# A change to a kernel

A Trainium2 kernel in raw Bass. Each change is traced through the code before it is run; then its result is given, and at the end why.

## The inputs

From the reference program:

~~~python
D_MODEL = 1024
BATCH = 1
SEQ = 256
DEPTH = 2
DEC_BATCH = 1
DEC_SEQ = 64
PAST_LEN = 256
CHUNK = 64
MLA_HEADS = 8
Q_RANK = 256
KV_RANK = 256
NOPE_DIM = 64
ROPE_DIM = 32
V_DIM = 64
ROPE_THETA = 10000.0
Q_BLOCK = 128
ATTN_SCALE = (NOPE_DIM + ROPE_DIM) ** -0.5
MLSTM_HEADS = 4
MLSTM_DH = 128
MLSTM_WIDTH = MLSTM_HEADS * MLSTM_DH
GMLP_GROUPS = 4
GMLP_DG = 128
GMLP_WIDTH = GMLP_GROUPS * GMLP_DG
GMLP_CHUNK = 128
BRANCH_WIDTH = 512
N_BRANCH = 3
N_EXPERTS = 16
N_GROUPS = 4
EXPERTS_PER_GROUP = N_EXPERTS // N_GROUPS
TOP_K = 2
D_EXPERT = 256
D_SHARED = 256
DN_ALPHA = (2 * DEPTH) ** 0.25
DN_BETA = (8 * DEPTH) ** -0.25
EPS = 1e-5
IN_SIZES = (Q_RANK, KV_RANK, ROPE_DIM, MLSTM_WIDTH, MLSTM_WIDTH, MLSTM_WIDTH,
            MLSTM_HEADS, MLSTM_HEADS, MLSTM_WIDTH, GMLP_WIDTH, GMLP_WIDTH, N_BRANCH * D_MODEL)
D_IN = sum(IN_SIZES)
FGATE_OFF = sum(IN_SIZES[:7])
kernel_name = 'streaming_hybrid_mla_mlstm_gmlp_moe'
~~~

The reference program's inputs, by name, type and shape:

~~~text
x_prompt: float32 [1, 256, 1024]
x_sample: float32 [1, 64, 1024]
cache_mla_ckv: float32 [2, 1, 256, 256]
cache_mla_krope: float32 [2, 1, 256, 32]
state_mlstm_c: float32 [2, 1, 4, 128, 128]
state_mlstm_n: float32 [2, 1, 4, 128]
state_mlstm_m: float32 [2, 1, 4]
w_in: float32 [2, 1024, 6696]
b_in: float32 [2, 6696]
q_norm_g: float32 [2, 256]
kv_norm_g: float32 [2, 256]
w_uq: float32 [2, 256, 768]
w_ukv: float32 [2, 256, 1024]
gmlp_ln_g: float32 [2, 512]
gmlp_ln_b: float32 [2, 512]
gmlp_ws: float32 [2, 4, 128, 128]
gmlp_bs: float32 [2, 4, 128]
w_branch: float32 [2, 3, 512, 1024]
w_out: float32 [2, 1024, 1024]
ln1_g: float32 [2, 1024]
ln1_b: float32 [2, 1024]
router_w: float32 [1024, 16]
router_b: float32 [16]
moe_w_gate: float32 [2, 16, 1024, 256]
moe_w_up: float32 [2, 16, 1024, 256]
moe_w_down: float32 [2, 16, 256, 1024]
shared_w_gate: float32 [2, 1024, 256]
shared_w_up: float32 [2, 1024, 256]
shared_w_down: float32 [2, 256, 1024]
ln2_g: float32 [2, 1024]
ln2_b: float32 [2, 1024]
~~~

## The kernel

This version passes the check below. Parts that the changes do not touch are left out, as marked.

~~~python
from contextlib import ExitStack
import concourse.bass as bass
import numpy as np
from concourse import mybir
F32, F16 = mybir.dt.float32, mybir.dt.float16
ALU = mybir.AluOpType
ACT = mybir.ActivationFunctionType
AXX = mybir.AxisListType.X
P = 128
DM, L = 1024, 2
TP, TS, PAST = 256, 64, 256
T = TP + TS
KD = DM // P
HEADS, NOPE, ROPE, VD, RANK = 8, 64, 32, 64, 256
MH, DH, CH = 4, 128, 64
NCH = T // CH
GW = 512
EXPERTS, GROUPS, PER_GROUP, DE = 16, 4, 4, 256
ALPHA = (2 * L) ** 0.25
EPS = 1e-5
ATT_SCALE = (NOPE + ROPE) ** -0.5
KSCALE = DH ** -0.5
NEG = -1e30
MROW = NOPE + ROPE
KATT = MROW + 2
KEYS = PAST + T
KH = KEYS // 2
WS = 64.0
XS = 4.0
UN = 1.0 / (WS * XS)
GS = 1024.0
CAP = P
H0 = 2 * T
SLOTS = 4
LEAD = 3
RAW = 8
BLK = 8 * P
FRONT = 9
# ... lines 39 to 41 left out
O0 = B0 + 12
# ... lines 43 to 45 left out
NB = D1 + EXPERTS + 1
assert D1 + EXPERTS + 1 == NB
def slot(l, n):
    return (l * NB + n) % SLOTS
C_FRONT, C_MLSTM, C_GATE = 0, 6, 22
C_QG, C_KVG, C_L1G, C_L1B, C_L2G, C_L2B, NPAR = 46, 48, 50, 58, 66, 74, 82
TILES = [(0, P), (P, P), (2 * P, TS)]
class Signal:
    def __init__(self, ctx, nc, name, per, before=0):
        self.sem, self.per, self.before = ctx.enter_context(nc.semaphore(name)), per, before
    def value(self, layer, n):
        return layer * self.per + (n + self.before)
def build_trunk(nc, d):
    with ExitStack() as ctx:
        def sb(name, shape, dt=F32):
            return ctx.enter_context(nc.sbuf_tensor(name, shape, dt))
        def sig(name, per, before=0):
            return Signal(ctx, nc, name, per, before)
        w32 = sb("w32", [P, RAW, BLK])
        whi = sb("whi", [P, SLOTS, BLK], F16)
        wlo = sb("wlo", [P, SLOTS, BLK], F16)
# ... lines 67 to 69 left out
        acc = sb("acc", [P, KD * T])
# ... lines 71 to 80 left out
        HEND = H0 + 2 * EXPERTS * CAP
# ... lines 82 to 94 left out
        mhi = arena_b[:, 0:4 * T].bitcast(F16).rearrange("p (n t) -> p n t", t=T)
        mlo = arena_b[:, 4 * T:8 * T].bitcast(F16).rearrange("p (n t) -> p n t", t=T)
# ... lines 97 to 186 left out
        bank = [ctx.enter_context(nc.psum_tensor(f"bank{i}", [P, 512], F32)) for i in range(8)]
# ... lines 188 to 198 left out
        blk_done = sig("blk_done", NB)
# ... lines 200 to 202 left out
        z_ev = sig("z_ev", 53)
# ... lines 204 to 252 left out
        m_used = sig("m_used", 24, 4)
        m_hi = sig("m_hi", KD)
        m_lo = sig("m_lo", KD)
        acc_pre = sig("acc_pre", 2)
        y_done = sig("y_done", 2 * KD)
        y_sq = sig("y_sq", 2 * KD)
        y_sum = sig("y_sum", 2)
# ... lines 260 to 271 left out
        g_tr = sig("g_tr", 1)
        g_hi = sig("g_hi", 1)
        g_lo = sig("g_lo", 1)
        gm_set = sig("gm_set", 1)
        pos_ps = sig("pos_ps", 1)
        oh_set = sig("oh_set", 1)
        most_set = sig("most_set", 1)
        xt_ps = sig("xt_ps", 12)
        xt_ev = sig("xt_ev", 12)
        gt_h = sig("gt_h", 1)
        gt_l = sig("gt_l", 1)
        xg_ps = sig("xg_ps", 20)
        xg_ev = sig("xg_ev", 20)
        ot_ps = sig("ot_ps", GROUPS)
        ot_ev = sig("ot_ev", GROUPS, 1)
        yg_hi = sig("yg_hi", 2 * GROUPS)
        yg_lo = sig("yg_lo", 2 * GROUPS, 2)
        e_tanh = sig("e_tanh", EXPERTS)
        e_free = sig("e_free", EXPERTS, 2)
        e_prod = sig("e_prod", EXPERTS, 2)
        e_hi = sig("e_hi", EXPERTS)
        e_lo = sig("e_lo", EXPERTS)
        sums = sig("sums", 8)
        gb_ps = sig("gb_ps", EXPERTS)
        u_tanh = sig("u_tanh", 2 * (EXPERTS + 1))
        u_free = sig("u_free", 2 * (EXPERTS + 1))
        u_prod = sig("u_prod", 2 * (EXPERTS + 1))
        u_hi = sig("u_hi", 2 * (EXPERTS + 1))
        u_lo = sig("u_lo", 2 * (EXPERTS + 1))
        N_CONST = 13
        block = ctx.enter_context(nc.Block())
        @block.sync
        def _(sp):
            H = KD // 2 * T
            sp.dma_start(xT[:, 0:H], d["x"][:, 0:H]).then_inc(x_in.sem, 16)
            sp.dma_start(xT[:, H:KD * T], d["x"][:, H:KD * T]).then_inc(x_in2.sem, 16)
            def load(n):
                sp.dma_start(w32[:, n % RAW, :], d["w"][n * P:(n + 1) * P, :]
                             ).then_inc(loaded[n % RAW].sem, 16)
            for n in range(SLOTS):
                load(n)
                if n == 0:
                    sp.dma_start(par[:, :], d["par"]).then_inc(par_in.sem, 16)
            for dst, name in ((ident[:, :], "ident"), (mmask[:, :], "mmask"),
                              (scan_keep[:, :], "scan_keep"), (mats16[:, :, :], "mats16"),
                              (slot_no[:, :], "slot_no"),
                              (m_init[:, :], "m_init"),
                              (cosT[:, :], "cos"), (sinT[:, :], "sin"),
                              (rw[:, :, :], "rw"), (exp_sel[:, :], "exp_sel"),
                              (rank4[:, :, :], "rank4"), (rank16[:, :, :], "rank16")):
                sp.dma_start(dst, d[name]).then_inc(consts_in.sem, 16)
            sp.dma_start(rb[:, :, :].rearrange("p a e -> p (a e)"),
                         d["rb"].partition_broadcast(P)).then_inc(consts_in.sem, 16)
            def front_out(l):
                sp.wait_ge(c_hi.sem, c_hi.value(l, 3))
                sp.dma_start(d["ckv"][bass.ds(l * P, P), :],
                             kv_out[:, :, :].rearrange("p k t -> p (k t)")).then_inc(stored.sem, 16)
                sp.wait_ge(kr_done.sem, kr_done.value(l, 1))
                sp.dma_start(d["kr_out"][bass.ds(l * ROPE, ROPE), :], kr[:, PAST:KEYS]
                             ).then_inc(stored.sem, 16)
                sp.wait_ge(r_arg.sem, r_arg.value(l, 1))
                sp.dma_start(d["m_out"][bass.ds(l * MH, MH), :], m_at[:, :]).then_inc(stored.sem, 16)
            def key_rows(l):
                sp.wait_ge(c_lo.sem, c_lo.value(l, 3))
                sp.dma_start(k_att[NOPE:MROW, :, :], kr.unsqueeze(1).broadcast_to([ROPE, 4, KEYS])
                             ).then_inc(att_rows.sem, 16)
                sp.dma_start(k_att[MROW:KATT, :, :],
                             d["att_mask"][:, T:T + KEYS].unsqueeze(1).broadcast_to([2, 4, KEYS])
                             ).then_inc(att_rows.sem, 16)
            def query_rows(l):
                sp.wait_ge(num_ps.sem, num_ps.value(l, MH))
                sp.dma_start(q_att[MROW:KATT, :, :],
                             d["att_mask"][:, 0:T].unsqueeze(1).broadcast_to([2, 4, T])
                             ).then_inc(att_rows.sem, 16)
# ... lines 346 to 362 left out
            for n in range(SLOTS, L * NB):
                if n >= RAW:
                    sp.wait_ge(lo_done.sem, n - RAW + 1)
                load(n)
                if n % NB == U0 and n < NB * (L - 1):
                    layer_load(n // NB + 1)
                if n % NB == M0 + RAW + 2:
# ... lines 370 to 380 left out
        def _(pool):
            nc.gpsimd.memset(ones[:, :], 1.0).then_inc(consts_set.sem, 1)
            nc.gpsimd.memset(ones_dm[:, :], 1.0 / DM).then_inc(consts_set.sem, 1)
            nc.gpsimd.memset(eps_col[:, :], EPS).then_inc(consts_set.sem, 1)
            nc.gpsimd.memset(m_at[:, :], 0.0).then_inc(consts_set.sem, 1)
            nc.gpsimd.memset(stat[:, :, :], 1.0).then_inc(consts_set.sem, 1)
            nc.gpsimd.memset(gm16[:, :, :], 0.0).then_inc(consts_set.sem, 1)
            for first in (num_ps, att_done, dc_ps, h_done, g_done, s_ps, sp_ps, o_lo, t_sb, stored,
                          m_used, yg_lo, e_free, e_prod, ot_ev):
                pool.sem_inc(first.sem, first.before)
        N_SET = 6
        @block.scalar
        def _(act):
            A = nc.scalar.activation
            def hi_at(l, n):
                n += l * NB
                if n < L * NB:
                    act.wait_ge(loaded[n % RAW].sem, 16 * (n // RAW + 1))
                    if n >= SLOTS:
                        act.wait_ge(blk_done.sem, n + 1 - SLOTS)
                    A(whi[:, n % SLOTS, :], w32[:, n % RAW, :], ACT.Copy, scale=WS
                      ).then_inc(hi_done.sem, 1)
# ... lines 403 to 417 left out
            def square(l, k, c):
                act.wait_ge(y_done.sem, y_done.value(l, KD * k + c + 1))
                if c >= 4:
                    act.wait_ge(sq_sum.sem, sq_sum.value(l, (KD - 1) * k + max(1, c - 4)))
                A(ysq[:, c % 4, :], acc[:, c * T:(c + 1) * T], ACT.Square).then_inc(y_sq.sem, 1)
            act.wait_ge(x_in.sem, 16)
            for c in range(KD):
# ... lines 425 to 431 left out
            for l in range(0, L):
                def hi_lead(g):
                    hi_at(l, g + LEAD)
# ... lines 435 to 517 left out
                for h in range(0, MH):
                    g0 = h * MPER + M0
                    def evac(step, dst, func, par_t, col, scale=UN):
                        act.wait_ge(blk_done.sem, blk_done.value(l, g0 + (step + 1)))
                        A(dst, bank[(M0 + step) % 4][:, 0:T], func, scale=scale,
                          bias=par_t[:, bass.ds(col, 1)]).then_inc(z_ev.sem, 1)
                    def hi_m(step):
                        hi_at(l, g0 + (step + LEAD))
# ... lines 526 to 567 left out
                    def hi_a(step):
                        hi_at(l, g0 + (step + LEAD))
# ... lines 570 to 584 left out
                    def gate_tanh(j):
                        act.wait_ge(blk_done.sem, blk_done.value(l, g0 + (3 + j)))
                        A(gates[:, bass.ds((hf * 6 + (12 + j)) * T, T)],
                          bank[j % 4][:, 0:T], ACT.Tanh, scale=UN / 2,
                          bias=par_h[:, bass.ds(hf * 6 + (C_GATE + 12 + j), 1)]).then_inc(z_ev.sem, 1)
# ... lines 590 to 616 left out
                    def out_hi(p):
                        act.wait_ge(o_ps.sem, o_ps.value(l, hf * 6 + (3 * p + 3)))
                        A(br_hi[:, bass.ds((hf * 2 + p) * T, T)], bank[7][:, 0:T], ACT.Copy,
                          scale=XS).then_inc(o_hi.sem, 1)
# ... lines 621 to 635 left out
                for c in range(KD):
                    act.wait_ge(m_used.sem, m_used.value(l, 17 + c))
                    A(mhi[:, c, :], acc[:, c * T:(c + 1) * T], ACT.Copy, scale=UN * XS / 2
                      ).then_inc(m_hi.sem, 1)
                act.wait_ge(m_lo.sem, m_lo.value(l, KD))
                if l:
                    act.wait_ge(x_res.sem, x_res.value(l - 1, 1))
                A(acc[:, :], xT[:, :], ACT.Copy, scale=ALPHA).then_inc(acc_pre.sem, 1)
                act.wait_ge(stored.sem, stored.value(l, 16 * (4 + 2 * MH)))
                A(rw_hi[:, :, :], rw[:, :, :], ACT.Copy, scale=WS).then_inc(rw_h.sem, 1)
# ... lines 646 to 650 left out
                UPB = [(U0 + j) % 4 for j in range(4)]
                UE = 2 * (EXPERTS + 1)
                def x_tokens(j):
                    for n in range(3 * j, 3 * j + 3):
                        act.wait_ge(xt_ps.sem, xt_ps.value(l, n + 1))
                        A(x_tok[:, n * 512:(n + 1) * 512], bank[4 + n % 3][:, :], ACT.Copy
                          ).then_inc(xt_ev.sem, 1)
# ... lines 658 to 663 left out
                def shared_tanh(f):
                    act.wait_ge(blk_done.sem, blk_done.value(l, U0 + 2 * f + 1))
                    A(ht[:, :], bank[UPB[2 * f]][:, 0:T], ACT.Tanh, scale=UN / 2).then_inc(u_tanh.sem, 1)
                def shared_hi(f):
                    act.wait_ge(u_prod.sem, u_prod.value(l, f + 1))
                    A(hhi[:, f * T:(f + 1) * T], h2[:, :], ACT.Copy, scale=UN * UN * XS / 2
                      ).then_inc(u_hi.sem, 1)
# ... lines 671 to 679 left out
                def gates_hi():
                    act.wait_ge(g_sel.sem, g_sel.value(l, 1))
                    A(gt_hi[:, :, :], rt[:, 7], ACT.Copy, scale=GS).then_inc(gt_h.sem, 1)
                act.wait_ge(most_set.sem, most_set.value(l, 1))
                def expert_hi(e, W, h0):
                    g0 = e * 4 + (U0 + 4)
                    for f in range(2):
# ... lines 687 to 694 left out
                        A(hhi[:, bass.ds((e * 2 + f) * W + h0, W)], h2[:, 0:W], ACT.Copy,
                          scale=UN * UN * XS / (2 * GS)).then_inc(u_hi.sem, 1)
                fits = act.value_load(most_i[0:1, 0:1]) < CAP + 1
                with act.If(fits):
# ... lines 699 to 711 left out
                    for gg in range(0, GROUPS // 2):
                        for g2 in range(2):
                            act.wait_ge(ot_ps.sem, ot_ps.value(l, gg * 2 + (g2 + 1)))
                            A(slot_tok[:, bass.ds((gg * 2 + g2) * T, T)], bank[7][:, 0:T], ACT.Copy,
                              scale=1 / (UN * XS)).then_inc(ot_ev.sem, 1)
                            for qq in range(0, 2):
                                for e2 in range(2):
                                    e = gg * 8 + qq * 2 + (4 * g2 + e2)
                                    g0 = e * 4 + (U0 + 4)
                                    def hi_e(j):
                                        hi_at(l, g0 + (j + LEAD))
# ... lines 723 to 726 left out
                                    A(ht[:, 0:2 * CAP], bank[UPB[2 * e2]][:, 0:2 * CAP], ACT.Tanh,
                                      scale=UN / 2).then_inc(e_tanh.sem, 1)
                                    hi_e(3)
                                    act.wait_ge(xg_ps.sem, xg_ps.value(l, e + 5))
# ... lines 731 to 735 left out
                                    A(hhi[:, bass.ds(e * (2 * CAP) + H0, 2 * CAP)], h2[:, 0:2 * CAP],
                                      ACT.Copy, scale=UN * UN * XS / (2 * GS)).then_inc(e_hi.sem, 1)
                    def group_out(g, g2, hf):
                        act.wait_ge(blk_done.sem, blk_done.value(l, g * 4 + ((D0, D1)[hf] + 5)))
                        A(y_hi[:, bass.ds(g * 512, 512)], bank[(4, 2)[hf] + g2][:, :], ACT.Copy,
                          scale=UN * XS).then_inc(yg_hi.sem, 1)
                    for gg in range(0, GROUPS // 2):
                        for g2 in range(2):
# ... lines 744 to 794 left out
        def _(dve):
            V = nc.vector
            def lo_at(l, n):
                n += l * NB
                if n < L * NB:
                    dve.wait_ge(hi_done.sem, n + 1)
                    V.scalar_tensor_tensor(wlo[:, n % SLOTS, :], w32[:, n % RAW, :], WS,
                                           whi[:, n % SLOTS, :], ALU.mult, ALU.subtract
                                           ).then_inc(lo_done.sem, 1)
            def ln_vector(l, k, gain, bias):
                last = l == L - 1 and k == 1
                par_g = par_c if last else par_x
                dve.wait_ge(ln_musq.sem, ln_musq.value(l, k + 1))
                V.tensor_tensor(var[:, 0, :], bank[5 + 2 * k][:, 0:T], mu[:, 1, :], ALU.subtract)
                dve.drain()
                V.tensor_scalar(var[:, 0, :], var[:, 0, :], 0.0, None, ALU.max).then_inc(ln_var.sem, 1)
                V.tensor_copy(mu[:, 0, :], bank[4 + 2 * k][:, 0:T])
                dve.drain()
                def centred(c):
                    V.tensor_tensor(acc[:, c * T:(c + 1) * T], acc[:, c * T:(c + 1) * T], mu[:, 0, :],
                                    ALU.subtract)
                def scaled(c):
                    V.scalar_tensor_tensor(xT[:, c * T:(c + 1) * T], acc[:, c * T:(c + 1) * T],
                                           par_g[:, gain + c:gain + c + 1], ln_r[:, :], ALU.mult, ALU.mult
                                           ).then_inc(ln_t.sem, 1)
                def split(c):
                    dve.wait_ge(x_hi.sem, x_hi.value(l, KD * k + c + 1))
                    V.scalar_tensor_tensor(xlo[:, c, :], xT[:, c * T:(c + 1) * T],
                                           par_x[:, bias + c:bias + c + 1], xhi[:, c, :],
                                           ALU.add, ALU.subtract).then_inc(x_split.sem, 1)
                for c in range(5):
                    centred(c)
                dve.drain()
                dve.wait_ge(ln_std.sem, ln_std.value(l, k + 1))
                scaled(0)
                scaled(1)
                for c in range(2, 5):
                    scaled(c)
                    centred(c + 3)
                dve.drain()
                for c in range(5, KD):
                    scaled(c)
                if not last:
                    for c in range(KD):
                        split(c)
            def residual(l, k, c, b):
                V.scalar_tensor_tensor(acc[:, c * T:(c + 1) * T], bank[b][:, 0:T], UN,
                                       acc[:, c * T:(c + 1) * T], ALU.mult, ALU.add
                                       ).then_inc(y_done.sem, 1)
                if c:
                    dve.drain()
                    a = V.tensor_tensor(var[:, 0, :], acc[:, 0:T] if c == 1 else var[:, 0, :],
                                        acc[:, c * T:(c + 1) * T], ALU.add)
                if c == KD - 1:
                    a.then_inc(y_sum.sem, 1)
                if c > 1:
                    add_square(l, k, c - 1)
                if c == KD - 1:
                    add_square(l, k, c)
            def add_square(l, k, c):
                dve.wait_ge(y_sq.sem, y_sq.value(l, KD * k + c + 1))
                dve.drain()
                V.tensor_tensor(var[:, 1, :], ysq[:, 0, :] if c == 1 else var[:, 1, :], ysq[:, c % 4, :],
                                ALU.add).then_inc(sq_sum.sem, 1)
            for c in range(KD):
                dve.wait_ge(x_hi.sem, c + 1)
                V.scalar_tensor_tensor(xlo[:, c, :], xT[:, c * T:(c + 1) * T], XS, xhi[:, c, :],
                                       ALU.mult, ALU.subtract).then_inc(x_split.sem, 1)
            for n in range(LEAD + 1):
                lo_at(0, n)
            dve.wait_ge(consts_set.sem, N_SET)
            for l in range(0, L):
                def lo_lead(g):
                    n = g + LEAD
                    lo_at(l, n)
                lo_lead(1)
                dve.wait_ge(z_ev.sem, z_ev.value(l, 1))
# ... lines 872 to 898 left out
                for c in range(NCH):
                    s = c if c < 4 else 5
                    e = (c + 1) * CH - 1
                    dve.drain()
# ... lines 903 to 912 left out
                def chunks(ap):
                    return ap.rearrange("p (c t) -> p c t", t=CH)
                V.tensor_tensor(chunks(r_x[:, 1, 0:TP]), chunks(r_x[:, 0, 0:TP]), m_p, ALU.add)
                V.tensor_scalar(r_x[:, 1, TP:T], r_x[:, 0, TP:T], m_at[:, 5:6], None, ALU.add)
# ... lines 917 to 927 left out
                def tok_out(b, dst2, dst1, row, last):
                    V.scalar_tensor_tensor(dst2, bank[b][:, 0:2 * P].rearrange("p (i n) -> p i n", i=2),
                                           UN, row.unsqueeze(1).broadcast_to([P, 2, P]), ALU.mult,
                                           ALU.add)
                    V.scalar_tensor_tensor(dst1, bank[b][0:TS, 2 * P:3 * P], UN, row[0:TS, :],
                                           ALU.mult, ALU.add).then_inc(last.sem, 1)
                for i in range(4):
# ... lines 935 to 973 left out
                    def lo_m(step):
                        lo_at(l, g0 + (step + LEAD))
# ... lines 976 to 1007 left out
                    def decay(c):
                        return mrow_i[:, bass.ds(h * T + (c * CH + CH - 1), 1)]
# ... lines 1010 to 1080 left out
                for hf in range(0, 2):
                    g0 = hf * APER + A0
                    def lo_a(step):
                        lo_at(l, g0 + (step + LEAD))
                    dve.wait_ge(s_ps.sem, s_ps.value(l, hf * 6))
                    dve.wait_ge(blk_done.sem, blk_done.value(l, g0 + 1))
                    V.scalar_tensor_tensor(qr_t[:, 0, :], bank[6][:, 0:T], UN, cosT[:, :], ALU.mult,
                                           ALU.mult)
                    V.scalar_tensor_tensor(qr_t[:, 1, :], bank[7][:, 0:T], UN, sinT[:, :], ALU.mult,
                                           ALU.mult)
                    dve.drain()
# ... lines 1092 to 1099 left out
                    for j in range(2):
                        V.tensor_scalar(v_kv[:, 2 * j:2 * j + 2, :], bank[4 + j][:, :].rearrange(
                            "p (i n) -> p i n", i=2), UN, None, ALU.mult)
                    V.tensor_scalar(v_kv[0:TS, 4, :], bank[6][0:TS, 0:2 * P], UN, None, ALU.mult
                                    ).then_inc(v_ev.sem, 1)
                    def out_lo(p):
                        dve.wait_ge(o_hi.sem, o_hi.value(l, hf * 2 + (p + 1)))
                        V.scalar_tensor_tensor(br_lo[:, bass.ds((hf * 2 + p) * T, T)],
                                               bank[7][:, 0:T], XS,
                                               br_hi[:, bass.ds((hf * 2 + p) * T, T)], ALU.mult,
                                               ALU.subtract).then_inc(o_lo.sem, 1)
                    for j in range(6):
# ... lines 1112 to 1116 left out
                        dve.wait_ge(s_ps.sem, s_ps.value(l, u + 1))
                        w = 2 if j % 3 < 2 else 1
                        if w == 2:
                            V.tensor_reduce(sm[:, 0:1], b[:, 0:P], AXX, ALU.max)
                            V.tensor_reduce(sm[:, 1:2], b[:, P:3 * P], AXX, ALU.max)
                        else:
                            V.tensor_reduce(sm[:, 0:1], b[:, 0:T], AXX, ALU.max)
                        dve.drain()
# ... lines 1125 to 1129 left out
                        if w == 2:
                            V.tensor_scalar(prob[:, j % 2, 0:P], prob[:, j % 2, 0:P], sm[:, 6:7], None,
                                            ALU.mult)
                            V.tensor_scalar(prob[:, j % 2, P:3 * P], prob[:, j % 2, P:3 * P],
                                            sm[:, 7:8], None, ALU.mult).then_inc(p_norm.sem, 1)
                        else:
                            V.tensor_scalar(prob[:, j % 2, 0:T], prob[:, j % 2, 0:T], sm[:, 6:7], None,
                                            ALU.mult).then_inc(p_norm.sem, 1)
                    out_lo(1)
                for k in range(0, 3):
                    for j in range(4):
                        lo_at(l, k * 4 + (B0 + j + LEAD))
                        dve.wait_ge(blk_done.sem, blk_done.value(l, k * 4 + (B0 + j + 1)))
                        dve.wait_ge(z_ev.sem, z_ev.value(l, 53))
                        for i in range(2):
                            c = 2 * j + i
                            if k == 0:
                                V.scalar_tensor_tensor(acc[:, c * T:(c + 1) * T],
                                                       gates[:, bass.ds(c * T, T)], 1.0,
                                                       bank[c % 4][:, 0:T], ALU.add, ALU.mult
                                                       ).then_inc(m_used.sem, 1)
                                continue
                            V.scalar_tensor_tensor(mtmp[c % 2][:, :],
                                                   gates[:, bass.ds((k * 8 + c) * T, T)], 1.0,
                                                   bank[c % 4][:, 0:T], ALU.add, ALU.mult)
                            dve.drain()
                            V.tensor_tensor(acc[:, c * T:(c + 1) * T], acc[:, c * T:(c + 1) * T],
                                            mtmp[c % 2][:, :], ALU.add).then_inc(m_used.sem, 1)
                for c in range(KD):
                    dve.wait_ge(m_hi.sem, m_hi.value(l, c + 1))
                    V.scalar_tensor_tensor(mlo[:, c, :], acc[:, c * T:(c + 1) * T], UN * XS / 2,
                                           mhi[:, c, :], ALU.mult, ALU.subtract).then_inc(m_lo.sem, 1)
                V.memset(gate_hi, 0.0)
                V.memset(gate_lo, 0.0)
                V.memset(one_hot[:, GROUPS * 3 * CAP:], 0.0)
                dve.wait_ge(rw_h.sem, rw_h.value(l, 1))
                V.scalar_tensor_tensor(rw_lo[:, :, :], rw[:, :, :], WS, rw_hi[:, :, :], ALU.mult,
                                       ALU.subtract).then_inc(rw_l.sem, 1)
                for c in range(KD):
                    lo_lead(O0 + c)
                    dve.wait_ge(acc_pre.sem, acc_pre.value(l, 1))
                    dve.wait_ge(blk_done.sem, blk_done.value(l, O0 + c + 1))
                    residual(l, 0, c, (O0 + c) % 4)
                lo_lead(U0)
                ln_vector(l, 0, C_L1G, C_L1B)
                UPB = [(U0 + j) % 4 for j in range(4)]
                UE = 2 * (EXPERTS + 1)
                dve.wait_ge(r_e.sem, r_e.value(l, 1))
                S, SB, SM, EQ, KY, O1, O2 = range(1, 8)
                V.tensor_scalar(rt[:, S], rt[:, 0], 1.0, None, ALU.add)
                dve.drain()
                V.reciprocal(rt[:, S], rt[:, S])
                dve.drain()
                V.tensor_tensor(rt[:, SB], rt[:, S], rb[:, :, :], ALU.add)
                dve.drain()
                v4 = rt[:, SB].rearrange("p i (g q) -> p (i g) q", q=PER_GROUP)
                for n, (a, b) in enumerate(((0, 1), (0, 2), (0, 3), (1, 2), (1, 3), (2, 3))):
                    V.tensor_tensor(rp[:, :, n:n + 1], v4[:, :, a:a + 1], v4[:, :, b:b + 1], ALU.add)
                dve.drain()
                def g3(n):
                    return rg[:, n]
                V.tensor_reduce(g3(0).rearrange("p i g -> p (i g)"), rp[:, :, :], AXX, ALU.max)
                dve.drain()
                V.tensor_reduce(rg[:, 1, :, 0:1], g3(0), AXX, ALU.max)
                dve.drain()
                V.tensor_tensor(g3(2), g3(0), rg[:, 1, :, 0:1].broadcast_to([P, 3, GROUPS]), ALU.is_equal)
                dve.drain()
                V.tensor_tensor(g3(3), g3(2), rank4[:, :, :], ALU.mult)
                dve.drain()
                V.tensor_reduce(rg[:, 1, :, 1:2], g3(3), AXX, ALU.max)
                dve.drain()
                V.tensor_tensor(g3(4), g3(3), rg[:, 1, :, 1:2].broadcast_to([P, 3, GROUPS]), ALU.is_equal)
                dve.drain()
# ... lines 1203 to 1250 left out
                def hidden(n, ready1, f, W, c0, gate):
# ... lines 1252 to 1258 left out
                    dve.drain()
                    if gate is not None:
                        dve.wait_ge(gb_ps.sem, gb_ps.value(l, gate))
                        V.tensor_tensor(h2[:, 0:W], h1[:, 0:W], bank[4][:, 0:W], ALU.mult
                                        ).then_inc(u_prod.sem, 1)
                    else:
                        V.tensor_copy(h2[:, 0:W], h1[:, 0:W]).then_inc(u_prod.sem, 1)
                    dve.wait_ge(u_hi.sem, u_hi.value(l, n + 1))
                    scale = UN * UN * XS / (2 if gate is None else 2 * GS)
                    V.scalar_tensor_tensor(hlo[:, bass.ds(c0, W)], h2[:, 0:W], scale,
                                           hhi[:, bass.ds(c0, W)], ALU.mult, ALU.subtract
                                           ).then_inc(u_lo.sem, 1)
                dve.wait_ge(most_set.sem, most_set.value(l, 1))
                lo_lead(U0 + 2)
                dve.wait_ge(gt_h.sem, gt_h.value(l, 1))
                V.scalar_tensor_tensor(gt_lo[:, :, :], rt[:, 7], GS, gt_hi[:, :, :], ALU.mult,
                                       ALU.subtract).then_inc(gt_l.sem, 1)
                lo_lead(U0 + 3)
                def shared_lo():
                    for f in range(2):
                        hidden(f, U0 + (2 * f + 2), f, T, f * T, None)
                def expert_lo(e, W):
                    g0 = e * 4 + (U0 + 4)
                    for f in range(2):
                        lo_at(l, g0 + (2 * f + LEAD))
                        lo_at(l, g0 + (2 * f + 1 + LEAD))
                        hidden(e * 2 + (2 + f), g0 + (2 * f + 2), f, W, (e * 2 + f) * W + H0, e + 1)
                def half_out(hf):
                    dve.wait_ge(acc_pre.sem, acc_pre.value(l, 2))
                    for c in range(4):
                        dve.wait_ge(sums.sem, sums.value(l, 4 * hf + c + 1))
                        residual(l, 1, 4 * hf + c, ((0, 1, 2, 3), (4, 5, 0, 1))[hf][c])
                fits = dve.value_load(most_i[0:1, 0:1]) < CAP + 1
                with dve.If(fits):
                    shared_lo()
                    dve.wait_ge(g_hi.sem, g_hi.value(l, 1))
                    V.tensor_tensor(gate_lo[0:EXPERTS, :], bank[4][0:EXPERTS, :], gate_hi[0:EXPERTS, :],
                                    ALU.subtract).then_inc(g_lo.sem, 1)
                    lo_lead(U0 + 4)
                    W2 = 2 * CAP
                    def two(ap):
                        return ap.rearrange("p (f n) -> p f n", f=2)
                    for ee in range(0, EXPERTS // 2):
                        for e2 in range(2):
                            e = ee * 2 + e2
                            g0 = e * 4 + (U0 + 4)
                            def lo_e(j):
                                lo_at(l, g0 + (j + LEAD))
                            lo_e(1)
                            lo_e(2)
                            lo_e(3)
                            dve.wait_ge(e_tanh.sem, e_tanh.value(l, e + 1))
                            V.scalar_tensor_tensor(h1[:, 0:W2], ht[:, 0:W2], 1.0,
                                                   bank[UPB[2 * e2]][:, 0:W2], ALU.add, ALU.mult)
                            dve.drain()
                            dve.wait_ge(blk_done.sem, blk_done.value(l, g0 + 4))
                            V.tensor_tensor(h1[:, 0:W2], h1[:, 0:W2], bank[UPB[2 * e2 + 1]][:, 0:W2],
                                            ALU.mult).then_inc(e_free.sem, 1)
                            dve.drain()
                            dve.wait_ge(gb_ps.sem, gb_ps.value(l, e + 1))
                            V.tensor_tensor(two(h2[:, 0:W2]), two(h1[:, 0:W2]),
                                            bank[4 + 2 * e2][:, 0:CAP].unsqueeze(1).broadcast_to(
# ... lines 1321 to 1323 left out
                            V.scalar_tensor_tensor(hlo[:, bass.ds(e * W2 + H0, W2)], h2[:, 0:W2],
                                                   UN * UN * XS / (2 * GS),
                                                   hhi[:, bass.ds(e * W2 + H0, W2)], ALU.mult,
                                                   ALU.subtract).then_inc(e_lo.sem, 1)
                    def group_out(g, g2, hf):
                        dve.wait_ge(yg_hi.sem, yg_hi.value(l, g + (4 * hf + 1)))
                        V.scalar_tensor_tensor(y_lo[:, bass.ds(g * 512, 512)],
                                               bank[(4, 2)[hf] + g2][:, :], UN * XS,
                                               y_hi[:, bass.ds(g * 512, 512)], ALU.mult, ALU.subtract
                                               ).then_inc(yg_lo.sem, 1)
# ... lines 1334 to 1377 left out
        def _(pe):
            M = nc.tensor.matmul
            TR = nc.tensor.transpose
            def group(out, subs, s, rhs):
                n = 0
                for k, sub in enumerate(subs):
                    for w, part in ((whi, 0), (whi, 1), (wlo, 0)):
                        ins = M(out, w[:, s, sub * P:(sub + 1) * P], rhs(part, k), start=(n == 0),
                                stop=(n == 3 * len(subs) - 1))
                        n += 1
                return ins
            def x_rhs(part, k):
                return (xlo if part else xhi)[:, k, :]
            def ready(l, n):
                pe.wait_ge(lo_done.sem, lo_done.value(l, n + 1))
            def z_block(l, n, s, b):
                ready(l, n)
                group(bank[b][:, 0:T], range(8), s, x_rhs).then_inc(blk_done.sem, 1)
            def tok_block(l, n, s, b):
                ready(l, n)
                for i, (t0, m) in enumerate(TILES):
                    j = 0
                    for k in range(KD):
                        for x, w in ((xhi, whi), (xhi, wlo), (xlo, whi)):
                            ins = M(bank[b][0:m, i * P:(i + 1) * P], x[:, k, t0:t0 + m],
                                    w[:, s, k * P:(k + 1) * P], start=(j == 0), stop=(j == 3 * KD - 1))
                            j += 1
                ins.then_inc(blk_done.sem, 1)
            def stats(l, k):
                pe.wait_ge(y_sum.sem, y_sum.value(l, k + 1))
                M(bank[4 + 2 * k][:, 0:T], ones_dm[:, :], var[:, 0, :], start=True, stop=True)
                pe.wait_ge(sq_sum.sem, sq_sum.value(l, (k + 1) * (KD - 1)))
                M(bank[5 + 2 * k][:, 0:T], ones_dm[:, :], var[:, 1, :], start=True, stop=True
                  ).then_inc(ln_ps.sem, 1)
            def hi_passes(places, k):
                for b, s in places:
                    for w in (whi, wlo):
                        M(bank[b][:, 0:T], w[:, s, k * P:(k + 1) * P], xhi[:, k, :],
                          start=(k == 0 and w is whi), stop=False)
            def lo_passes(b, s, ready_x=None):
                for k in range(KD):
                    if ready_x is not None:
                        pe.wait_ge(x_split.sem, ready_x(k))
                    a = M(bank[b][:, 0:T], whi[:, s, k * P:(k + 1) * P], xlo[:, k, :], start=False,
                          stop=(k == KD - 1))
                a.then_inc(blk_done.sem, 1)
            pe.wait_ge(consts_set.sem, N_SET)
            for l in range(0, L):
                def z_wait(n):
                    pe.wait_ge(z_ev.sem, z_ev.value(l, n))
# ... lines 1428 to 1465 left out
                    def zb(step, freed_z, freed_v=None):
                        pe.wait_ge(z_ev.sem, z_ev.value(l, h * 7 + freed_z - 1))
                        if freed_v is not None:
                            pe.wait_ge(tokv.sem, tokv.value(l, freed_v))
                        return (l, g0 + step, slot(l, g0 + step), (M0 + step) % 4)
# ... lines 1471 to 1523 left out
                for hf in range(0, 2):
# ... lines 1525 to 1534 left out
                    a.then_inc(blk_done.sem, 1)
                    ready(l, g0 + 1)
                    pe.wait_ge(z_ev.sem, z_ev.value(l, hf * 10 + 33))
                    pe.wait_ge(t_sb.sem, t_sb.value(l, hf * 6))
                    for j in range(4):
                        k0 = (j % 2) * KH
                        group(bank[j][:, 0:KH], (2 * (j // 2), 2 * (j // 2) + 1), s1,
                              lambda part, k: (kv_lo if part else kv_hi)[:, k, k0:k0 + KH])
                    pe.wait_ge(q_ev.sem, q_ev.value(l, hf + 1))
                    pe.wait_ge(q_rot.sem, q_rot.value(l, hf + 1))
                    for i in range(5):
                        n = P if i < 4 else TS
                        j = 0
                        for k in range(2):
                            for x, w in ((kv_hi, whi), (kv_hi, wlo), (kv_lo, whi)):
                                a = M(bank[4 + i // 2][0:n, (i % 2) * 2 * P:(i % 2 + 1) * 2 * P],
                                      x[:, k, i * P:i * P + n],
# ... lines 1552 to 1555 left out
                    def scores(j):
# ... lines 1557 to 1565 left out
                        if r < 2:
                            hh = 2 * p + r
                            for q in range(2):
                                a = M(b[:, P * q:P * q + P * (q + 1)],
                                      q_att[0:KATT, hh, P * q:P * (q + 1)],
                                      k_att[0:KATT, hh, PAST:PAST + P * (q + 1)], start=True, stop=True)
                        else:
                            for r_ in range(2):
                                hh = 2 * p + r_
# ... lines 1575 to 1578 left out
                    def transposes(j):
                        pe.wait_ge(p_norm.sem, p_norm.value(l, hf * 6 + (j + 1)))
                        if j:
                            pe.wait_ge(t_sb.sem, t_sb.value(l, hf * 6 + j))
                        for i in range(3):
                            n = P if j % 3 < 2 or i < 2 else TS
                            a = TR(bank[6][0:n, i * P:(i + 1) * P], prob[:, j % 2, i * P:i * P + n],
                                   ident[:, :])
                        a.then_inc(t_ps.sem, 1)
                    def values(j):
                        p, r = j // 3, j % 3
                        pe.wait_ge(t_sb.sem, t_sb.value(l, hf * 6 + (j + 1)))
                        if j == 3:
                            pe.wait_ge(o_lo.sem, o_lo.value(l, hf * 2 + 1))
                        for r_ in ((r,) if r < 2 else (0, 1)):
                            vc = slice((2 * p + r_) * VD, (2 * p + r_ + 1) * VD)
                            o = bank[7][VD * r_:VD * (r_ + 1), :]
                            if r < 2:
                                M(o[:, 0:P], v_kv[:, 2, vc], prob_t[:, j % 2, 0, :], start=True,
                                  stop=True)
                                M(o[:, P:2 * P], v_kv[:, 2, vc], prob_t[:, j % 2, 1, :], start=True,
                                  stop=False)
                                a = M(o[:, P:2 * P], v_kv[:, 3, vc], prob_t[:, j % 2, 2, :],
                                      start=False, stop=True)
                            else:
                                qs = slice(TS * r_, TS * (r_ + 1))
                                for n, (kt, rows_) in enumerate(((0, P), (1, P), (4, TS))):
                                    a = M(o[:, TP:T], v_kv[0:rows_, kt, vc],
                                          prob_t[0:rows_, j % 2, n, qs], start=(n == 0), stop=(n == 2))
                        a.then_inc(o_ps.sem, 1)
                    for j in range(6):
                        scores(j)
                        if j:
                            transposes(j - 1)
                        if j >= 2:
                            values(j - 2)
                        pe.wait_ge(z_ev.sem, z_ev.value(l, hf * 10 + (34 + j)))
                        z_block(l, g0 + (2 + j), slot(l, g0 + 2 + j), j % 4)
                    transposes(5)
                    values(4)
                    values(5)
                for k in range(0, 3):
                    pe.wait_ge(z_ev.sem, z_ev.value(l, 53))
                    pe.wait_ge(bc_lo.sem, bc_lo.value(l, 2 * MH))
                    pe.wait_ge(o_lo.sem, o_lo.value(l, 4))
                    for j in range(4):
                        ready(l, k * 4 + (B0 + j))
                        for i in range(2):
                            c = 2 * j + i
                            pe.wait_ge(m_used.sem, m_used.value(l, k * 8 + (c - 3)))
                            a = group(bank[c % 4][:, 0:T], range(4 * i, 4 * i + 4), slot(l, B0 + j),
                                      lambda part, kt: (br_lo if part else br_hi)[
                                          :, bass.ds((k * 4 + kt) * T, T)])
                        a.then_inc(blk_done.sem, 1)
                for c in range(KD):
                    ready(l, O0 + c)
                    if c >= 4:
                        pe.wait_ge(y_done.sem, y_done.value(l, c - 3))
                    for k in range(KD):
                        if c == 0:
                            pe.wait_ge(m_lo.sem, m_lo.value(l, k + 1))
                        for w, m in ((whi, mhi), (whi, mlo), (wlo, mhi)):
                            a = M(bank[(O0 + c) % 4][:, 0:T], w[:, slot(l, O0 + c), k * P:(k + 1) * P],
                                  m[:, k, :], start=(k == 0 and w is whi and m is mhi),
                                  stop=(k == KD - 1 and w is wlo))
                    a.then_inc(blk_done.sem, 1)
                stats(l, 0)
                UPB = [(U0 + j) % 4 for j in range(4)]
                EYE, LE, ONE = (mats16[:, n, :] for n in range(3))
                pe.wait_ge(rw_l.sem, rw_l.value(l, 1))
                ready(l, U0 + 2)
                def router(k, passes):
                    for i in range(3):
                        t0 = min(i * P, T - P)
                        for x, w in passes:
                            a = M(bank[(4, 5, 7)[i]][:, i * EXPERTS:(i + 1) * EXPERTS], x[:, k, t0:t0 + P],
                                  w[:, k, :], start=(k == 0 and x is xhi and w is rw_hi),
                                  stop=(k == KD - 1 and x is xlo))
                    return a
                places = [(UPB[j], slot(l, U0 + j)) for j in range(3)]
                for k in range(KD):
                    pe.wait_ge(x_hi.sem, x_hi.value(l, k + 1))
                    hi_passes(places, k)
                    router(k, ((xhi, rw_hi), (xhi, rw_lo)))
                for k in range(KD):
                    pe.wait_ge(x_split.sem, x_split.value(l, k + 1))
                    a = router(k, ((xlo, rw_hi),))
                a.then_inc(r_ps.sem, 1)
                for b, s in places:
                    lo_passes(b, s)
                for j in range(4):
                    if j == 3:
                        z_block(l, U0 + j, slot(l, U0 + j), UPB[j])
                    if j == 3:
                        pe.wait_ge(most_set.sem, most_set.value(l, 1))
                    for n in range(3 * j, 3 * j + 3):
# ... lines 1675 to 1679 left out
                        for c in range(4):
                            a = M(bank[4 + n % 3][:, c * P:(c + 1) * P],
                                  (xlo if part else xhi)[:, 4 * half + c, t0:t0 + P], EYE, start=True,
                                  stop=True)
                        a.then_inc(xt_ps.sem, 1)
                    if j == 1:
                        pe.wait_ge(gm_set.sem, gm_set.value(l, 1))
                        for i in range(4):
                            for k in range(min(i, 2) + 1):
                                o = 64 + 4 * i if i < 3 else 80
                                a = M(bank[7][:, o:o + GROUPS], LE if k == i else ONE, gm16[:, k, :],
                                      start=(k == 0), stop=(k == min(i, 2)))
                        a.then_inc(pos_ps.sem, 1)
                def gate_rows(out, e, col, W):
                    M(out, exp_sel[:, bass.ds(e * P, P)], gate_hi[:, bass.ds(col, W)], start=True,
                      stop=False)
                    M(out, exp_sel[:, bass.ds(e * P, P)], gate_lo[:, bass.ds(col, W)], start=False,
                      stop=True).then_inc(gb_ps.sem, 1)
                half0, half1 = (0, 1, 2, 3), (4, 5, 0, 1)
                def down(l, n, s, banks, expert, first, last):
                    ready(l, n)
                    for kt in range(2):
                        for i, b in enumerate(banks):
                            for w, h_ in ((whi, hhi), (whi, hlo), (wlo, hhi)):
                                a = M(bank[b][:, 0:T], w[:, s, (4 * kt + i) * P:(4 * kt + i + 1) * P],
                                      h_[:, bass.ds((expert * 2 + kt) * T, T)],
                                      start=(first and kt == 0 and w is whi and h_ is hhi),
                                      stop=(last and kt == 1 and w is wlo))
                    a.then_inc(blk_done.sem, 1)
                def gather(b, g, q):
                    for c in range(4):
                        for i in range(3):
                            a = M(bank[b][:, c * P:(c + 1) * P],
                                  x_tok[:, bass.ds(q * 1536 + (i * 512 + c * P), P)],
                                  one_hot[:, bass.ds(g * (3 * CAP) + i * CAP, CAP)], start=(i == 0),
                                  stop=(i == 2))
                    a.then_inc(xg_ps.sem, 1)
                fits = pe.value_load(most_i[0:1, 0:1]) < CAP + 1
                with pe.If(fits):
# ... lines 1719 to 1726 left out
                    for i in range(3):
                        for part in (gt_hi, gt_lo):
                            a = M(bank[4][0:EXPERTS, :], part[:, i, :], slots[:, :, i, :],
                                  start=(i == 0 and part is gt_hi), stop=(i == 2 and part is gt_lo))
                    a.then_inc(g_tr.sem, 1)
                    for gg in range(0, GROUPS // 2):
# ... lines 1733 to 1762 left out
                    def group_down(g, g2, hf):
# ... lines 1764 to 1767 left out
                        if hf:
                            pe.wait_ge(y_done.sem, y_done.value(l, KD + 4))
                        pe.wait_ge(yg_lo.sem, yg_lo.value(l, g + (4 * hf - 1)))
                        for q in range(4):
# ... lines 1772 to 1800 left out
                    scatter(0, half0)
                    pe.wait_ge(y_done.sem, y_done.value(l, KD + 2))
                    down(l, D1, slot(l, D1), half1, 0, True, False)
                    for gg in range(0, GROUPS // 2):
# ... lines 1805 to 1808 left out
                with pe.Else():
# ... lines 1810 to 1834 left out
                    pe.sem_inc(sums.sem, 4)
                    pe.wait_ge(y_done.sem, y_done.value(l, KD + 2))
                    down(l, D1, slot(l, D1), half1, 0, True, False)
                    with pe.Fori(0, 3) as i:
# ... lines 1839 to 1846 left out
    def kt(w):
        return w.reshape(-1, P, w.shape[1]).transpose(1, 0, 2)
# ... lines 1849 to 1853 left out
    def cols(i):
        gate = np.full(P, -1)
        gate[0:MH] = gi + np.arange(MH)
        gate[32:32 + MH] = gf + np.arange(MH)
        gate[2 * ROPE:3 * ROPE] = kr + np.arange(ROPE)
        gate[3 * ROPE:P] = kr + swap
        tile = lambda base, n: base + n * P + np.arange(P)
        front = [gate, tile(cq, 0), tile(cq, 1), tile(ckv, 0), tile(ckv, 1)]
        heads = [[tile(q, h), tile(k, h), tile(v, h), tile(go, h), tile(gu, h)] for h in range(MH)]
        return front, [tile(gv, n) for n in range(4)], heads, [tile(gt, n) for n in range(24)]
# ... lines 1864 to 1869 left out
    for hf in range(2):
# ... lines 1871 to 1875 left out
        def take(a, c):
            return np.where(c >= 0, a[..., np.maximum(c, 0)], np.float32(0))
# ... lines 1878 to 1892 left out
        for hf in range(2):
# ... lines 1894 to 1916 left out
def _constants():
# ... lines 1918 to 1932 left out
    c = dict(
        cos=np.tile(np.concatenate([cos, cos]), (4, 1)), sin=np.tile(np.concatenate([-sin, sin]), (4, 1)),
# ... lines 1935 to 1943 left out
_OUTS = dict(y=(P, KD * T), ckv=(L * P, 2 * T), kr_out=(L * ROPE, T), m_out=(L * MH, 8),
             gv_out=(L * TS, GW), c_prompt=(L * MH * P, DH + 1), c_sample=(L * MH * P, DH + 1))
def kernel(**inputs):
# ... lines 1947 to 1953 left out
    arrays = dict(
        x=x.T.reshape(KD, P, T).transpose(1, 0, 2).reshape(P, KD * T), w=w, par=par, rows=rows,
        rb=np.tile(inp["router_b"], 3), rw=inp["router_w"].reshape(KD, P, EXPERTS).transpose(1, 0, 2),
# ... lines 1957 to 1963 left out
    d = {n: nc.dram_tensor(f"in_{n}", a.shape, mybir.dt.from_np(a.dtype), kind="ExternalInput").ap()
         for n, a in arrays.items()}
    d.update({n: nc.dram_tensor(f"out_{n}", s, F32, kind="ExternalOutput").ap() for n, s in _OUTS.items()})
    d["head_rows"] = nc.dram_tensor("head_rows", (1, 3 * MH * T), F32, kind="Internal").ap()
# ... lines 1968 to 1981 left out
~~~

## The check

Each version is built for the chip and then run in the instruction-level simulator with its race detector on. The run must end, and the outputs must be finite and agree with the reference within bounds. A version can fail by a data race, a semaphore race, a deadlock, NaN or inf, wrong values, a read of memory that it has not written, or a refusal by the build. The simulator fills memory that was never written with NaN and refuses most reads of bytes that still belong to an earlier tile.

## Change 1, to the kernel above

~~~diff
--- before.py
+++ after.py
@@ -1630,13 +1630,25 @@
                                       lambda part, kt: (br_lo if part else br_hi)[
                                           :, bass.ds((k * 4 + kt) * T, T)])
                         a.then_inc(blk_done.sem, 1)
-                for c in range(KD):
+                ready(l, O0 + 2)
+                for k in range(KD):
+                    pe.wait_ge(m_hi.sem, m_hi.value(l, k + 1))
+                    for c in range(3):
+                        for w in (whi, wlo):
+                            M(bank[(O0 + c) % 4][:, 0:T], w[:, slot(l, O0 + c), k * P:(k + 1) * P],
+                              mhi[:, k, :], start=(k == 0 and w is whi), stop=False)
+                for c in range(3):
+                    for k in range(KD):
+                        if c == 0:
+                            pe.wait_ge(m_lo.sem, m_lo.value(l, k + 1))
+                        a = M(bank[(O0 + c) % 4][:, 0:T], whi[:, slot(l, O0 + c), k * P:(k + 1) * P],
+                              mlo[:, k, :], start=False, stop=(k == KD - 1))
+                    a.then_inc(blk_done.sem, 1)
+                for c in range(3, KD):
                     ready(l, O0 + c)
                     if c >= 4:
                         pe.wait_ge(y_done.sem, y_done.value(l, c - 3))
                     for k in range(KD):
-                        if c == 0:
-                            pe.wait_ge(m_lo.sem, m_lo.value(l, k + 1))
                         for w, m in ((whi, mhi), (whi, mlo), (wlo, mhi)):
                             a = M(bank[(O0 + c) % 4][:, 0:T], w[:, slot(l, O0 + c), k * P:(k + 1) * P],
                                   m[:, k, :], start=(k == 0 and w is whi and m is mhi),
~~~

### Trace

**Step 1. The diff, in order.**
- The head of `for c in range(KD):` is replaced by `ready(l, O0 + 2)`, a wait on `lo_done`.
- New loop, k outer: it waits `m_hi` at k+1, then for c = 0, 1, 2 issues `whi` and `wlo` times `mhi[:, k, :]` into `bank[(O0 + c) % 4][:, 0:T]`.
- New loop, c = 0..2: it adds `whi` times `mlo[:, k, :]`, waits `m_lo` only at c = 0, and increments `blk_done` once per c.
- The old loop now runs c = 3..7. Its `if c == 0` wait on `m_lo` is removed.

**Step 2. Block arithmetic.** `O0 = B0 + 12`; the lines giving `B0` are left out. The combine loop uses blocks B0 to B0+11, and the output projection uses O0 to O0+7. New code touches three consecutive residues modulo 4, so three of banks 0 to 3, whichever `O0 % 4` is. Any three of four banks include at least one of banks 2 and 3.

**Step 3. Can `ready(l, O0 + 2)` hang?** It waits for `lo_done` at block O0+2 = B0+14. On DVE, `lo_at(l, k * 4 + (B0 + j + LEAD))` at k = 2, j = 3 is block B0 + 8 + 3 + 3 = B0+14. It stands before that trip's `blk_done` wait. ACT's conversion in `hi_at` waits `blk_done` at n + 1 - SLOTS, a count reaching through block B0+10, which PE finishes as k = 2, j = 2, before the new wait. Some of ACT's call sites are left out, but DVE must already get past this `lo_at` in the passing code before it can read the last branch blocks. No cycle appears.

**Step 4. Operands and start flags.** The new matmuls take F16 weights and F16 `mhi`/`mlo` and write 320 fp32 columns, within a 512-column bank. The first matmul per bank is k = 0 with `whi`, `start=True`; everything later has `start=False`. The three groups are in three separate banks, so one group's start clears no other group's bits (the Trainium skill's page on PSUM confines the clear to the bank holding the output). Per block the product set is the same three terms as before, only reordered. The arithmetic is legal and complete.

**Step 5. Who writes `mhi` and `mlo` first?** ACT writes `mhi[:, c, :]` and increments `m_hi`; PE waits `m_hi.value(l, k + 1)` before slice k. DVE writes `mlo[:, c, :]` and increments `m_lo`; PE waits for all eight during the c = 0 trip, and c = 1, 2 and 3..7 follow that on PE. The trimmed wait inside the c = 3..7 loop is therefore covered for operand data.

**Step 6. What else did the old `m_lo` wait order?** In the old code the first write to any output bank came after `m_lo` reached 1. DVE issues the first `mlo` after the whole k = 0..2 combine loop, whose instructions read `bank[c % 4][:, 0:T]`. ACT's `mhi` slice 7 also needs `m_used` at 24. For the first old matmul the closing fact was DVE's position after its own combine reads. Question: does `m_hi` at 1 carry the same order?

**Step 7. The value of `m_hi` at 1.** ACT runs `act.wait_ge(m_used.sem, m_used.value(l, 17 + c))`; at c = 0 this is 17 real increments in the layer (plus 4 initial ones). Increments 1 to 16 are k = 0 and 1. Increment 17 is k = 2, c = 0. So `m_hi` at 1 says nothing of DVE's k = 2 reads at c = 2..7.

**Step 8. What PE itself has waited for.** In its own combine loop PE waits `m_used.value(l, k * 8 + (c - 3))`; at k = 2, c = 7 that is 20, so reads c = 0..3 are finished. Then PE fills banks 0..3 for c = 4..7. The reads of those fills are increments 21 to 24, and none of them has been waited for.

**Step 9. Does `ready(l, O0 + 2)` supply the missing order?** DVE's stream at k = 2 is: j = 2 trip with reads c = 4 (bank 0) and c = 5 (bank 1); then `lo_at` for B0+14, which produces the awaited increment; then `dve.wait_ge(blk_done...)` for B0+11; then reads c = 6 (bank 2) and c = 7 (bank 3). The increment comes after the reads of banks 0 and 1 in DVE's queue, but before the reads of banks 2 and 3. It cannot cover these two.

**Step 10. The collision run by hand.** PE finishes c = 7 and increments `blk_done`. DVE now wakes and starts `V.scalar_tensor_tensor(mtmp[0][:, :], gates..., bank[2]...)`, drains, adds, then reads bank 3. PE meanwhile finds `lo_done` satisfied and `m_hi` at 1 reachable from read c = 0 long before. It issues two matmuls per bank over three banks, with `start=True` on the first of each. At least one of banks 2 and 3 is overwritten. No semaphore connects that write to increment 23 or 24. At k = 6 and k = 7 `m_hi` finally implies those reads, but the start write was issued at k = 0.

**Step 11. Could ACT's order delay `m_hi` 1 enough?** Some ACT lines before its loop are left out. The printed loop waits increment 17 before 18 and so on up to 24, a staggered chain, and shows no wait on 23 or 24 ahead of the first `mhi`. The verdict rests on that printed chain.

**Step 12. Remaining places.** Bank (O0+3) % 4 is first written at c = 3, after all `m_lo` waits, so its combine read is done. For c = 4..7, `y_done` at c - 3 frees the reused bank after its residual read. `blk_done` still increases once per block in order, so slot reuse by ACT remains counted correctly. Router and statistics code is unaffected.

**Step 13. Weighing.** The fault met first is PE's early start write into bank 2 or 3 (or both) against DVE's k = 2, c = 6, 7 reads. The Trainium skill's PSUM page says a TensorE write and a VectorE read on one bank and quadrant must be kept apart by a semaphore, and none does here. Wrong sums could follow, but the unordered access is there first. The forecast is a reported data race on PSUM.

Verdict before the run: it fails with a data race (chance of passing: 4 in 100).

### Result

The version failed with a data race.

~~~text
PsumBankConflict: PSUM bank conflict (core 0): DVE READ(bank2) and the earlier PE WRITE(bank2) both use PSUM bank 2, partitions 0-31, and nothing orders them: the earlier instruction is PE instruction #2323 and engine DVE is only synchronized with PE instructions through #2314.
Prior Instruction I-10986 :  PE Matmult out=[dt.float32@bank2_set:[[512, 128], [1, 320]]] in=[dt.float16@arena_b_set+320:[[10880, 128], [1, 320]], dt.float16@whi_set+2176:[[4096, 128], [1, 128]]] start_tensor_calc=False stop_tensor_calc=False tile_size=(128, 128) tile_position=(0, 0) 
Current Instruction I-4982 : DVE TensorScalarPtr wait:S[z_ev]>=53 out=[dt.float32@gu_set:[[320, 128], [1, 320]]] in=[dt.float32@arena_a_set+7040:[[7680, 128], [1, 320]], 1, dt.float32@bank2_set:[[512, 128], [1, 320]]] op0=AluOpType.add reverse0=False op1=AluOpType.mult reverse1=False apply_transpose=False is_tensor_scalar_addr=False is_scalar_tensor_tensor=True is_tensor_tensor_scan=False negate_second_output=False 
~~~

## Trying a fix

Steps 7 to 10 found this. The DVE read of bank2 is k = 2, c = 6 (`gates` offset 7040 = 22 * 320); PE #2323 is an early `mhi` matmul, slice 1. A repair must order all eight reads before them: PE needs `m_used` at 24.

~~~diff
--- before.py
+++ after.py
@@ -1632,4 +1632,5 @@
                         a.then_inc(blk_done.sem, 1)
                 ready(l, O0 + 2)
+                pe.wait_ge(m_used.sem, m_used.value(l, 3 * KD))
                 for k in range(KD):
                     pe.wait_ge(m_hi.sem, m_hi.value(l, k + 1))
~~~

Increment 24 follows the drained reads of banks 2 and 3 in DVE's order, so every new write comes after them, while `mhi` products still need no `mlo`. It needs only `blk_done` increments that PE has already issued, so no cycle appears. ACT already waits for the same count. The remaining risk is a second fault in left-out lines; the printed slot and bank counts look sound. Chance of passing: 93 in 100.

The patched version passed the check.

The pass confirms that the wait for 24 closes the reported race; the patched version was not run on a chip. It cures the fault. "A repair must order all eight reads" is too strong: matmuls into bank 0 or 1 need no wait for the last two reads. "It needs only `blk_done` increments" is false: DVE also waits on `z_ev` and `hi_done`, both already covered by PE's waits.

## Why change 1 failed

The Trainium skill's PSUM page requires a semaphore guard by bank and quadrant. Before the change, `if c == 0: pe.wait_ge(m_lo.sem, ...)` stood ahead of the first output matmul. DVE issues the first `mlo` only after all its combine reads, so that wait also protected the banks. A run on a chip could go wrong too, since the matmul can collide with the read or overwrite a product not yet read (not run).

The trace in hindsight. Steps 7 to 10 decided it, and their counts hold. One wording is wrong in step 8: after the wait of 20, "Then PE fills banks 0..3 for c = 4..7". The c = 4, 5 and 6 groups follow waits of 17, 18 and 19; only c = 7 follows 20. The conclusion is unaffected. The result names one of the banks left open by the unprinted `B0` in steps 2 and 10; it does not say whether bank 3 is written too. The reported write is a k = 1 matmul with `start_tensor_calc=False`; step 10 described the k = 0 start write. The result agrees with step 11's reliance on ACT's printed chain.

To carry over. When matmuls are moved ahead of a wait that was written for their operands, check whether that wait also kept PE from overwriting PSUM banks another engine had yet to read, and count what the weaker wait proves for each bank.
